# A change to a kernel

A Trainium2 kernel in raw Bass. Each change is traced through the code before it is run; then its result is given, and at the end why.

## The inputs

From the reference program:

~~~python
D_MODEL = 1024
BATCH = 1
SEQ = 256
DEPTH = 2
DEC_BATCH = 1
DEC_SEQ = 1024
PAST_LEN = 256
GRID_W = 64
EPS = 1e-6
ADA_CHUNKS = 6
DN_HEADS = 4
DN_DK = 128
DN_DV = 128
DN_CONV = 3
DN_CHUNK = 64
QK_WIDTH = DN_HEADS * DN_DK
V_WIDTH = DN_HEADS * DN_DV
POOL_WINDOWS = (2, 4, 8, 16)
POOL_GROUPS = 4
POOL_WIDTH = D_MODEL // 2
POOL_GW = POOL_WIDTH // POOL_GROUPS
OFF_Z = 2 * QK_WIDTH + V_WIDTH
OFF_AB = OFF_Z + V_WIDTH
OFF_POOL = OFF_AB + 4 * DN_HEADS
MIX0_IN = OFF_POOL + POOL_WIDTH
HY_WIDTH = D_MODEL
HY_ORDER = 2
HY_SHORT = 3
HY_EMB = 33
HY_BANDS = (HY_EMB - 1) // 2
HY_FFN = 64
HY_MAX_DECAY = math.log(1e-2) / 0.3
HY_MIN_DECAY = math.log(1e-2) / 1.5
FFN_HIDDEN = 2816
FFN_CONV = 3
kernel_name = 'hybrid_deltanet_pool_hyena_diffusion_step'
~~~

The reference program's inputs, by name, type and shape:

~~~text
x_prompt: float32 [1, 256, 1024]
x_sample: float32 [1, 1024, 1024]
state_l0_fwd: float32 [1, 4, 128, 128]
state_l0_bwd: float32 [1, 4, 128, 128]
c: float32 [1, 1024]
c_ctx: float32 [1024]
l0_ada_w: float32 [1024, 6144]
l0_ada_b: float32 [6144]
l0_norm1: float32 [1024]
l0_w_in: float32 [1024, 2576]
l0_dn_conv_w: float32 [3, 1536]
l0_dn_a_log: float32 [2, 4]
l0_dn_dt_bias: float32 [2, 4]
l0_dn_norm_w: float32 [128]
l0_pool_w: float32 [4, 128, 128]
l0_pool_scale: float32 [512]
l0_w_out: float32 [1024, 1024]
l0_norm2: float32 [1024]
l0_ffn_up: float32 [1024, 5632]
l0_ffn_conv_w: float32 [3, 3, 2816]
l0_ffn_conv_b: float32 [2816]
l0_ffn_down: float32 [2816, 1024]
l1_ada_w: float32 [1024, 6144]
l1_ada_b: float32 [6144]
l1_norm1: float32 [1024]
l1_w_in: float32 [1024, 3072]
l1_hy_short_w: float32 [3, 3072]
l1_hy_short_b: float32 [3072]
l1_hy_w1: float32 [33, 64]
l1_hy_b1: float32 [64]
l1_hy_w2: float32 [64, 64]
l1_hy_b2: float32 [64]
l1_hy_w3: float32 [64, 64]
l1_hy_b3: float32 [64]
l1_hy_w4: float32 [64, 4096]
l1_hy_freq: float32 [64]
l1_hy_bias: float32 [2, 1024]
l1_w_out: float32 [1024, 1024]
l1_norm2: float32 [1024]
l1_ffn_up: float32 [1024, 5632]
l1_ffn_conv_w: float32 [3, 3, 2816]
l1_ffn_conv_b: float32 [2816]
l1_ffn_down: float32 [2816, 1024]
final_norm: float32 [1024]
~~~

## The kernel

This version passes the check below. Parts that the changes do not touch are left out, as marked.

~~~python
import math
from contextlib import ExitStack
import concourse.bass as bass
import numpy as np
from concourse import mybir
F32 = mybir.dt.float32
F32R = mybir.dt.float32r
ALU = mybir.AluOpType
ACT = mybir.ActivationFunctionType
AX = mybir.AxisListType
P = 128
D = 1024
KD = D // P
NS, NP_ = 1024, 256
N = NS + NP_
NT = N // P
# ... lines 17 to 23 left out
KH = HIDDEN // P
# ... lines 25 to 47 left out
    sq = np.zeros((P, 8, P))
# ... lines 49 to 61 left out
    inv = np.zeros((4, N))
    for g, w in enumerate(WINDOWS):
        for a, n, _ in GROUPS:
# ... lines 65 to 79 left out
    lo, hi = math.log(1e-2) / 1.5, math.log(1e-2) / 0.3
# ... lines 81 to 115 left out
    def __init__(self, sem, names, rounds=1, before=0):
        self.sem, self.names, self.rounds, self.before = sem, list(names), rounds, before
        self.index = {s: i for i, s in enumerate(self.names)}
        assert len(self.index) == len(self.names)
        self.made = 0
    def at(self, step, round_=0):
        return self.before + round_ * len(self.names) + self.index[step] + 1
    def end(self):
        return self.before + self.rounds * len(self.names)
    def did(self, step, round_=0):
        self.made += 1
        assert self.before + self.made == self.at(step, round_), (self.names, step, round_, self.made)
        return self.sem, 1
def build(nc, A, OUT):
    with ExitStack() as ctx:
        def sem(name):
            return ctx.enter_context(nc.semaphore(name))
        pieces = []
        PS = ctx.enter_context(nc.psum_tensor("PS", [P, 8, 512], F32))
        PSF = PS[:, :, :].rearrange("p b n -> p (b n)")
        class Region:
            def __init__(self, a, b):
                self.a, self.b = a, b
            def take(self, *shape, dtype=F32):
                n = math.prod(shape)
                self.a = -(-self.a // 8) * 8
                assert self.a + n <= self.b, (self.a, n, self.b)
                pieces.append(nc.alloc_sbuf_tensor_at(f"piece{len(pieces)}", [P, n], dtype, offset=BASE + 4 * self.a))
                v = pieces[-1][:, :]
                self.a += n
                if len(shape) == 2:
                    v = v.rearrange("p (a b) -> p a b", b=shape[1])
                if len(shape) == 3:
                    v = v.rearrange("p (a b c) -> p a b c", b=shape[1], c=shape[2])
                return v
# ... lines 151 to 153 left out
        XT_AT, HT_AT, FIX_AT, W_AT = 0, KD * N, 3 * KD * N, 3 * KD * N + 1400
        XT = Region(XT_AT, HT_AT).take(KD, N)
        hr = Region(HT_AT, FIX_AT)
        (HH, HH32), (HL, _) = hr.half(KD, N), hr.half(KD, N)
        fix = Region(FIX_AT, W_AT)
        VC = fix.take(VTILES * P)
        ident = fix.take(P)
        ones = fix.take(P)
        MOD = fix.take(2, 48, 2)
        SCALE_A = fix.take(5, KD, 2)
        eps = fix.take(1)
        CS = fix.take(KD, 2)
        SEL = fix.take(2)
        def vec(name, i=0, n=1):
            return VC[:, VCOL[name] + i:VCOL[name] + i + n]
# ... lines 169 to 174 left out
        used = {}
        def steps(name, names, rounds=1):
            handle, before = used.get(name) or (sem(name), 0)
            s = Steps(handle, names, rounds, before)
            used[name] = handle, s.end()
            return s
        landings = {}
        class Landing:
            def __init__(self, name, count):
                self.sem, self.before = landings.get(name) or (sem(name), 0)
                landings[name] = self.sem, self.before + 16 * count
            def at(self, k):
                return self.sem, self.before + 16 * k
        def ended(eng, *which):
            for s in which:
                eng.wait_ge(s.sem, s.end())
        progs = {"sp": [], "pe": [], "ve": [], "ac": [], "po": []}
        def program(engine):
            def add(f):
                progs[engine].append(f)
                return f
            return add
# ... lines 197 to 227 left out
        def _(pe):
            pe.wait_ge(s_const, 32)
            pe.wait_ge(s_rows, 16 * nvec[0])
            for half in range(2):
                for t in range(3):
                    m = pe.transpose(PS[:, half, t * P:(t + 1) * P], VR[:, 3 * half + t, :], ident)
                m.then_inc(*pe0.did(f"turn{half}"))
        @program("ve")
        def _(ve):
            ve.memset(VR, 0.0).then_inc(*ve0.did("zero_rows"))
            ve.memset(eps, EPS).then_inc(*ve0.did("eps"))
            ve.wait_ge(s_cond, 32)
            ve.tensor_copy(CS.rearrange("p k j -> p j k"), CR).then_inc(*ve0.did("pair"))
            ve.memset(CW, 0.0).then_inc(*ve0.did("blank"))
            ve.wait_ge(s_const, 32)
            ve.tensor_reduce(SEL, ident.rearrange("p (g c) -> p c g", c=P // 4)[:, 0:2, :], AX.X, ALU.add).then_inc(*ve0.did("select"))
            ve.wait_ge(ac0.sem, ac0.at("silu"))
            ve.wait_ge(ve0.sem, ve0.at("blank"))
            ve.tensor_copy(CW[:, :, 0:2], CS).then_inc(*ve00.did("wide"))
        @program("ac")
        def _(ac):
            for half in range(2):
                ac.wait_ge(pe0.sem, pe0.at(f"turn{half}"))
                ac.activation(VC[:, half * 384:(half + 1) * 384], PS[:, half, 0:384], ACT.Copy)\
                    .then_inc(*ac0.did(f"cols{half}"))
            ac.wait_ge(ve0.sem, ve0.at("pair"))
            ac.activation(CS, CS, ACT.Silu).then_inc(*ac0.did("silu"))
# ... lines 255 to 265 left out
                    eng.wait_ge(pe.sem, pe.at("hi", t - slots))
# ... lines 267 to 269 left out
            def turn(eng, t):
                eng.wait_ge(s_x[t % slots], 16 * (t // slots + 1))
                for half, who in ((0, ve), (1, ac)):
                    if t >= len(pairs):
                        eng.wait_ge(who.sem, who.at(("lo", "hi")[half], t - len(pairs)))
                    for k in range(4):
                        kk = 4 * half + k
                        m = eng.transpose(PS[:, bank(t) + half, k * P:(k + 1) * P], XR[t % slots][:, kk * P:(kk + 1) * P], ident)
                    m.then_inc(*pe.did(("lo", "hi")[half], t))
            def low_channels(eng, t):
                eng.wait_ge(pe.sem, pe.at("lo", t))
                eng.tensor_copy(XT[:, 0:4, t * P:(t + 1) * P], PS[:, bank(t), :].rearrange("p (k t) -> p k t", t=P)).then_inc(*ve.did("lo", t))
                eng.wait_ge(ac.sem, ac.at("square", t))
                eng.tensor_reduce(SS[:, t:t + 1], SQX[t % 2], AX.X, ALU.add).then_inc(*ve.did("sum", t))
# ... lines 284 to 286 left out
                    eng.wait_ge(ve.sem, ve.at("sum", t - 2))
                eng.activation(SQX[t % 2], XR[t % slots], ACT.Square).then_inc(*ac.did("square", t))
                eng.wait_ge(pe.sem, pe.at("hi", t))
# ... lines 290 to 305 left out
        def _(sp):
            for n in range(NA):
                for t in ((0, 1, 2), (3, 4, 5), (6, 7), (8, 9))[n]:
                    x_fetch(sp, t)
                src = A["l0_ada_w"].rearrange("(p k) n -> p k n", k=KD)[:, :, n * 512:(n + 1) * 512]
                sp.dma_start(AW[n % RAWS], src).then_inc(s_aw[n % RAWS], 16)
        @program("ac")
        def _(ac):
            for n in range(NT):
                x_high(ac, n)
# ... lines 316 to 345 left out
                    ve.wait_ge(peT0.sem, peT0.at("turn", n - 2))
# ... lines 347 to 359 left out
            ve.tensor_copy(SCALE_A[:, 4], bcast(vec("final_norm", 0, 8), 2)).then_inc(*veM.did("last"))
        prev = [pe0, ve0, ve00, ac0, peA, peT0, veR, veM] + x_steps
        LO_ON_VE = (2, 5, 7)
        W_FREE, HL_END = (W_AT, W_AT + 3 * N), (FIX_AT - 3 * N, FIX_AT)
        def norm(prev, x_ready, squares, which, shift, early, order=range(KD)):
# ... lines 365 to 385 left out
            def _(eng):
                ended(eng, *prev)
                eng.wait_ge(poS.sem, poS.end())
                for t in range(NT):
                    m = eng.matmul(PS[:, 6, t:t + 1], SQ[0][:, t * P:(t + 1) * P], ones[:, 0:1], start=True, stop=True)
                m.then_inc(*pe.did("sum"))
                eng.wait_ge(ve.sem, ve.at("diag"))
                for b, (a, n) in enumerate(CHUNKS):
                    m = eng.matmul(PS[:, 3 + b, 0:n], ones, DIAG[:, a // P:(a + n) // P, :].rearrange("p t c -> p (t c)"), start=True, stop=True)
                m.then_inc(*pe.did("spread"))
# ... lines 396 to 405 left out
                eng.wait_ge(pe.sem, pe.at("sum"))
# ... lines 407 to 418 left out
                eng.wait_ge(ac2.sem, ac2.at("root"))
                eng.reciprocal(SS, SS).then_inc(*ve.did("inv"))
                eng.wait_ge(ve.sem, ve.at("inv"))
# ... lines 422 to 436 left out
            def _(eng):
                for k in range(1, KD):
                    eng.wait_ge(ac.sem, ac.at("sq", k))
                    if k > 1:
                        eng.wait_ge(poS.sem, poS.at(f"add{k - 1}"))
                    eng.tensor_tensor(SQ[0], SQ[0], slot(k), ALU.add).then_inc(*poS.did(f"add{k}"))
                early["po"](eng)
                for k in po_tiles:
                    eng.wait_ge(ac3.sem, ac3.at(f"hi{k}"))
                    eng.tensor_tensor(HL[:, k, :], T[k % 4], HH32[:, k, :], ALU.subtract).then_inc(*po.did(f"lo{k}"))
# ... lines 447 to 465 left out
            def _(eng):
                eng.wait_ge(ve.sem, ve.at("diag"))
                for b, (a, n) in enumerate(CHUNKS):
                    m = eng.matmul(PS[:, 3 + b, 0:n], ones, DIAG[:, a // P:(a + n) // P, :].rearrange("p t c -> p (t c)"), start=True, stop=True)
                m.then_inc(*pe.did("sum"))
# ... lines 471 to 485 left out
                eng.wait_ge(ac2.sem, ac2.at("root"))
                ended(eng, *prev)
                eng.reciprocal(SS, SS).then_inc(*ve.did("inv"))
                eng.wait_ge(ve.sem, ve.at("inv"))
# ... lines 490 to 504 left out
            def _(eng):
                early["po"](eng)
                for k in po_tiles:
                    eng.wait_ge(ac3.sem, ac3.at(f"hi{k}"))
                    eng.tensor_tensor(HL[:, k, :], T[k % 4], HH32[:, k, :], ALU.subtract).then_inc(*po.did(f"lo{k}"))
# ... lines 510 to 520 left out
                        eng.wait_ge(self.po.sem, self.po.at("lo", i - raws))
                        eng.wait_ge(self.ac.sem, self.ac.at("hi", i - raws))
# ... lines 523 to 530 left out
                        eng.wait_ge(self.pe.sem, self.pe.at("used", i - 2))
# ... lines 532 to 535 left out
                    eng.wait_ge(self.ac.sem, self.ac.at("hi", i))
# ... lines 537 to 539 left out
                    eng.wait_ge(self.po.sem, self.po.at("lo", i))
# ... lines 541 to 552 left out
        def mixer_even(before_norm, prev, h_ready, early):
# ... lines 554 to 618 left out
                    eng.wait_ge(peBt.sem, peBt.at("turn", h - 2))
                eng.activation(BR[h % 2], PS[:, 6 + h % 2, 0:256], ACT.Copy).then_inc(*acBr.did("rows", h))
            def modulation(eng):
                eng.wait_ge(peBt.sem, peBt.end())
                for layer, lo, hi, at in ((0, 4 * NA, 48, 0), (1, 0, 4, (48 - 4 * NA) // 4)):
                    for odd in range(2):
                        n = (hi - lo) // 4
                        out = MOD[:, layer, lo:hi].rearrange("p (a b c) j -> p a b c j", b=2, c=2)[:, :, odd]
                        bias = vec(f"l{layer}_ada_b", lo, hi - lo).rearrange("p (a b c) -> p a b c", b=2, c=2)[:, :, odd].unsqueeze(3).to_broadcast([P, n, 2, 2])
# ... lines 628 to 630 left out
                for i in range(1, 2):
                    layer, second = divmod(i, 2)
# ... lines 633 to 635 left out
                for i in range(1, 2):
                    layer, second = divmod(i, 2)
# ... lines 638 to 726 left out
                            eng.wait_ge(acN.sem, acN.at("sq", n))
# ... lines 728 to 768 left out
            def _(eng):
                ended(eng, *prev)
                eng.wait_ge(veZ.sem, veZ.end())
                for i, (kind, g, _) in enumerate(tiles):
# ... lines 773 to 776 left out
                    if 0 <= i - 7 < N_L2:
                        eng.wait_ge(peN.sem, peN.at("s", i - 7))
                        RB, before = RBS[i - 7], i - 8 if i == 14 else i - 9
# ... lines 780 to 790 left out
                    eng.wait_ge(pe.sem, pe.at("used", i))
# ... lines 792 to 823 left out
            def _(eng):
                ended(eng, *prev)
                for i in range(n_t):
                    if i >= 2:
                        ring.lo(eng, i)
            @program("ve")
            def _(eng):
# ... lines 831 to 833 left out
                for g, w in enumerate(WINDOWS):
                    eng.wait_ge(ac.sem, ac.at("p", g))
                    src = UPAD
                    for i in range(doubled[g]):
# ... lines 838 to 841 left out
                        dst, sh = (PA, PB)[i % 2], 1 << i
# ... lines 843 to 858 left out
                for i in range(12):
# ... lines 860 to 866 left out
                        eng.wait_ge(veN.sem, veN.at("inv", i - 3))
# ... lines 868 to 871 left out
                    for k in range(3):
                        wcol = vec("l0_dn_conv_w", 12 * k + pos[kind] + g)
                        src, dst = PAD[:, k:k + PADN - 2], CV[:, 1:PADN - 1]
# ... lines 875 to 903 left out
                eng.tensor_tensor(HL[:, 4 + g, :], PO[:, g, :], HH32[:, 4 + g, :], ALU.subtract).then_inc(*poP.did("lo", g))
# ... lines 905 to 935 left out
            def chunk(it, d):
                first, count = (0, NS // P) if it < NS // P else (NS // P, NP_ // P)
# ... lines 938 to 1041 left out
            def _(eng):
                ended(eng, *part1, *part2)
                eng.wait_ge(s_small, 64)
                for stage, d, it in SCHEDULE:
                    pe, ve, ac, po, bf, cc, c = pe_d[d], ve_d[d], ac_d[d], po_d[d], B[d], C[d], chunk(it, d)
                    v = int(stage[1:]) if stage[1:].isdigit() else 0
                    def tt(step, out, a, b, op):
# ... lines 1049 to 1190 left out
            def _(eng):
                ended(eng, *part3)
                eng.dma_start(ZT[:, :, NS:N], z_dram[:, :, NS:N].rearrange("h p n -> p h n")).then_inc(s_zb, 16)
                load_out(eng, 1)
                eng.dma_start(XT[:, HEADS:KD], spill[:, HEADS:KD]).then_inc(s_spill, 16)
                eng.wait_ge(poH.sem, poH.end())
                eng.dma_start(XT[:, 0:HEADS], spill[:, 0:HEADS]).then_inc(s_zb, 16)
                for i in range(2, KD):
                    load_out(eng, i)
            @program("pe")
            def _(eng):
                ended(eng, *part3)
                def out_step(i, k, first, last):
                    eng.wait_ge(*((poH.sem, poH.at("lo", k)) if k < HEADS else (poP.sem, poP.at("lo", k - 4))))
# ... lines 1205 to 1209 left out
                    eng.wait_ge(acH.sem, acH.at("sq", i))
# ... lines 1211 to 1221 left out
                first, last = HEADS, HEADS - 1
# ... lines 1223 to 1265 left out
            def _(eng):
# ... lines 1267 to 1269 left out
                    eng.wait_ge(acH.sem, acH.at("sq", i))
# ... lines 1271 to 1273 left out
                eng.wait_ge(veH.sem, veH.at("inv"))
# ... lines 1275 to 1278 left out
                def scale(i):
# ... lines 1280 to 1293 left out
                    eng.wait_ge(ring_out.pe.sem, ring_out.pe.at("used", i))
# ... lines 1295 to 1301 left out
            def _(eng):
                ended(eng, *part3)
                ring_out.lo(eng, 1)
                for i in range(HEADS):
                    eng.wait_ge(acHi.sem, acHi.at("hi", i))
                    eng.tensor_tensor(HL[:, i, :], OT[:, i, :], HH32[:, i, :], ALU.subtract).then_inc(*poH.did("lo", i))
                for i in range(2, KD):
                    ring_out.lo(eng, i)
            part4 = [peH, peHb, acH, acHr, acHi, veH, poH]
            def x_ready(eng, k):
                eng.wait_ge(veP.sem, veP.at("p", OUT_ORDER.index(k)))
            return x_ready, OUT_ORDER, part4 + [ring_out.pe, ring_out.ac, ring_out.po, veP]
        def project(weight, w_free, prev, layer, x_back):
            ring = weight_ring(Region(W_AT + 8 * N, ARENA), KD)
# ... lines 1316 to 1318 left out
            def _(eng):
                ended(eng, *w_free)
                for i in range(KD):
                    ring.load(eng, i, wv[:, :, i * P:(i + 1) * P], (KD, P))
            @program("pe")
            def _(eng):
                ended(eng, *prev)
                for i in range(KD):
                    ring.ready(eng, i)
                    if i >= 2:
                        eng.wait_ge(ve.sem, ve.at("p", i - 2))
                    wh, wl = ring.get(i, (KD, P))
                    for k in range(KD):
                        m = product(eng, 3 * (i % 2), (wh[:, k, :], wl[:, k, :]), (HH[:, k], HL[:, k]), k == 0, k == KD - 1)
                    m.then_inc(*ring.pe.did("used", i))
            @program("ac")
            def _(eng):
                ended(eng, *w_free)
                for i in range(KD):
                    ring.hi(eng, i)
            @program("po")
            def _(eng):
                for i in range(KD):
                    ring.lo(eng, i)
            @program("ve")
            def _(eng):
                ended(eng, *prev)
                eng.wait_ge(*x_back)
                for i in range(KD):
                    eng.wait_ge(ring.pe.sem, ring.pe.at("used", i))
                    for a, n, j in GROUPS:
                        at = 1536 * (i % 2) + a
                        eng.scalar_tensor_tensor(XT[:, i, a:a + n], PSF[:, at:at + n], MOD[:, layer, 16 + i, j:j + 1],
                                                 XT[:, i, a:a + n], ALU.mult, ALU.add).then_inc(*ve.did("sp"[j], i))
            def x_ready(eng, k):
                eng.wait_ge(ve.sem, ve.at("p", k))
# ... lines 1355 to 1361 stand in the diff
            CV = [r.take(N) for _ in range(2)]
            GRID = (ROWS + 2) * (GRID_W + 2)
            PAD = r.take(GRID + NP_ + 2)
            items = []
            for j in range(KH):
                items += [("a", j, 0), ("g", j, 0)]
                for g, tiles in enumerate(GROUPS_OF):
                    if j == min(tiles[-1] + (1 if len(tiles) == 3 else 2), KH - 1):
                        items += [("d", g, m) for m in range(4)]
            at = {it: i for i, it in enumerate(items)}
            ring = weight_ring(r, len(items), 1)
            early.update(ac=lambda eng: [ring.hi(eng, i, size(i)) for i in range(2)], po=lambda eng: [ring.lo(eng, i, size(i)) for i in range(2)])
            pe = ring.pe
            NQ, Q_CHUNK = (2 * KH, 4) if layer == 0 else (0, 0)
            if NQ:
                QW, QR = r.take(KD, P), [r.take(P) for _ in range(2)]
                assert r.a <= ARENA - 256
                peQ, peQt = steps("pe_ada", ["rows"], NQ), steps("pe_ada_turn", ["turn"], NQ)
# ... lines 1380 to 1384 left out
            ac = steps("ac_ffn", ["grid", "line", "gelu", "hi"], KH)
            veZ = steps("ve_zeroffn", ["pad"])
            ve = steps("ve_ffn", taps + ["hid"], KH)
            veD = steps("ve_resffn", ["s0", "p0", "s1", "p1"], 4 * len(GROUPS_OF))
            po = steps("po_ffn", ["lo"], KH)
            peD = steps("pe_down", ["half"], 4 * len(GROUPS_OF))
            upv = A[f"l{layer}_ffn_up"].rearrange("(k p) n -> p k n", p=P)
            down = A[f"l{layer}_ffn_down"]
            w_name, b_name = f"l{layer}_ffn_conv_w", f"l{layer}_ffn_conv_b"
            def shape(item):
                return (len(GROUPS_OF[item[1]]), 2 * P) if item[0] == "d" else (KD, P)
# ... lines 1396 to 1398 left out
            def _(eng):
                ended(eng, *before_norm)
                for i, (kind, j, m) in enumerate(items):
# ... lines 1402 to 1408 left out
                    if i and items[i - 1][0] in "ag" and NQ:
# ... lines 1410 to 1413 left out
                        eng.dma_start(QW, A["l1_ada_w"].rearrange("(p k) n -> p k n", k=KD)[:, :, at:at + P]).then_inc(s_aw[2], 16)
            def turn(eng, q):
                eng.wait_ge(acQ.sem, acQ.at("rows", q))
                at_ = P + 2 * (q // 2)
                eng.matmul(PS[:, 6 + q % 2, at_:at_ + 2], QR[q % 2], SEL, start=True, stop=True).then_inc(*peQt.did("turn", q))
            @program("pe")
            def _(eng):
                for i, (kind, j, mp) in enumerate(items):
# ... lines 1422 to 1431 left out
                    if kind in "ag":
                        for k in range(KD):
# ... lines 1434 to 1436 left out
                            if k == KD - 1:
                                m.then_inc(*pe.did("used", i))
# ... lines 1439 to 1449 left out
                    if mp == 0 and j == len(GROUPS_OF) - 1 and NQ:
                        turn(eng, NQ - 1)
                    if mp == 0:
                        eng.wait_ge(po.sem, po.at("lo", tiles[-1]))
                    before = [q for q in range(i) if items[q][0] in "ag"][-1]
                    rnd = 4 * j + mp
                    for half in range(2):
                        if items[i - 1][0] != "d":
                            eng.wait_ge(*((ac.sem, ac.at("line", items[before][1])) if half == 0 else (ve.sem, ve.at("hid", items[before][1]))))
                        else:
                            eng.wait_ge(veD.sem, veD.at(f"p{half}", rnd - 1))
                        for n, tl in enumerate(tiles):
                            (hh, _), (hl, _) = HIDS[tl % SLOTS]
                            cs = slice(half * P, (half + 1) * P)
# ... lines 1464 to 1466 left out
                    m.then_inc(*pe.did("used", i))
            @program("ac")
            def _(eng):
                ended(eng, *prev)
                eng.wait_ge(veZ.sem, veZ.end())
                for i, (kind, j, m) in enumerate(items):
                    if kind in "ag" and NQ:
                        q = quarter(kind, j)
                        eng.wait_ge(peQ.sem, peQ.at("rows", q))
                        if q >= 2:
                            eng.wait_ge(peQt.sem, peQt.at("turn", q - 2))
                        eng.activation(QR[q % 2], PS[:, 6 + q % 2, 0:P], ACT.Copy).then_inc(*acQ.did("rows", q))
                    if kind == "a":
                        eng.wait_ge(pe.sem, pe.at("used", i))
# ... lines 1481 to 1483 left out
                        eng.activation(inner, psum(0, NS).rearrange("p (r c) -> p r c", c=GRID_W), ACT.Copy).then_inc(*ac.did("grid", j))
                        eng.activation(PAD[:, GRID + 1:GRID + 1 + NP_], PSF[:, NS:N], ACT.Copy).then_inc(*ac.did("line", j))
                        ring.hi(eng, i + 2, size(i + 2))
                        eng.wait_ge(ve.sem, ve.at("line2", j))
                        eng.activation(CV[j % 2], CV[j % 2], ACT.Gelu_apprx_tanh).then_inc(*ac.did("gelu", j))
                    elif kind == "g":
                        ring.hi(eng, i + 2, size(i + 2))
# ... lines 1491 to 1501 stand in the diff
                        (_, hh), (hl, _) = HIDS[j % SLOTS]
                        eng.tensor_tensor(hl, CV[j % 2], hh, ALU.subtract).then_inc(*po.did("lo", j))
            @program("ve")
            def _(eng):
                ended(eng, *prev)
                eng.memset(PAD, 0.0).then_inc(*veZ.did("pad"))
                for i, (kind, j, mp) in enumerate(items):
                    if kind == "d" and j == len(GROUPS_OF) - 1 and mp == 0 and NQ:
                        eng.wait_ge(peQt.sem, peQt.end())
                        for odd in range(2):
                            out = MOD[:, 1, Q_CHUNK:48].rearrange("p (a b) j -> p a b j", b=2)[:, :, odd]
                            bias = vec("l1_ada_b", Q_CHUNK, NQ).rearrange("p (a b) -> p a b", b=2)[:, :, odd]
                            two = PS[:, 6 + odd, P:P + NQ].rearrange("p (a j) -> p a j", j=2)
                            eng.tensor_tensor(out, two, bcast(bias, 2), ALU.add).then_inc(*veQ.did(f"mod{odd}"))
# ... lines 1516 to 1520 left out
                        for i_ in (2, 3):
                            eng.tensor_tensor(SCALE_A[:, i_], SCALE_A[:, i_], bcast(vec(f"l1_norm{i_ - 1}", 0, 8), 2), ALU.mult).then_inc(*veQ.did(f"scale{i_}"))
                    if kind == "a":
# ... lines 1524 to 1526 left out
                            eng.wait_ge(po.sem, po.at("lo", j - 2))
                        eng.wait_ge(ac.sem, ac.at("line", j))
                        for k in range(9):
                            w = vec(w_name, k * KH + j)
                            src = grid[:, k // 3:k // 3 + ROWS, k % 3:k % 3 + GRID_W]
                            if k == 0:
                                eng.tensor_scalar(acc, src, w, vec(b_name, j), ALU.mult, ALU.add).then_inc(*ve.did("grid0", j))
# ... lines 1534 to 1536 left out
                        for k in range(3):
                            w = vec(w_name, (3 + k) * KH + j)
                            src, dst = PAD[:, GRID + k:GRID + k + NP_], CV[j % 2][:, NS:N]
                            if k == 0:
                                eng.tensor_scalar(dst, src, w, vec(b_name, j), ALU.mult, ALU.add).then_inc(*ve.did("line0", j))
                            else:
                                eng.wait_ge(ve.sem, ve.at(f"line{k - 1}", j))
                                eng.scalar_tensor_tensor(dst, src, w, dst, ALU.mult, ALU.add).then_inc(*ve.did(f"line{k}", j))
                    elif kind == "g":
                        eng.wait_ge(ac.sem, ac.at("gelu", j))
                        eng.wait_ge(pe.sem, pe.at("used", i))
                        eng.tensor_tensor(CV[j % 2], CV[j % 2], psum(3, N), ALU.mult).then_inc(*ve.did("hid", j))
                    else:
                        rnd = 4 * j + mp
                        for half in range(2):
                            eng.wait_ge(*((pe.sem, pe.at("used", i)) if half else (peD.sem, peD.at("half", rnd))))
                            mm = 2 * mp + half
                            for a, n, c in GROUPS:
                                at_ = 1536 * half + a
                                eng.scalar_tensor_tensor(XT[:, mm, a:a + n], PSF[:, at_:at_ + n], MOD[:, layer, 40 + mm, c:c + 1],
                                                         XT[:, mm, a:a + n], ALU.mult, ALU.add).then_inc(*veD.did("sp"[c] + str(half), rnd))
# ... lines 1558 to 1567 stand in the diff
        JOBS = [(c, order) for c in range(NCH) for order in range(2)]
        MAGIC = 1.5 * 2.0 ** 23
        TWO_PI_HI = 6.28125
        TWO_PI_LO = 2 * math.pi - TWO_PI_HI
        def row(ap, a, n):
            return ap[:, a:a + n, :].rearrange("p a c -> p (a c)")
        def pair(ap, a, b, n=1):
# ... lines 1575 to 1606 left out
        def unfold(eng, run, K, a, b, m, th, out, dst):
# ... lines 1608 to 1639 left out
        def mixer_hyena(before_norm, prev, h_ready, early):
# ... lines 1641 to 1652 left out
            PADN = N + 4
            ring_from = r.a
            ring_at, r.a = Region(r.a, r.a + 5 * 1024), r.a + 5 * 1024
            PAD, CV = r.take(PADN), [r.take(PADN) for _ in range(2)]
# ... lines 1657 to 1663 left out
            filt_dram = {"s": nc.dram_tensor("filters_s", (len(JOBS), P, 17, HC), F32, kind="Internal").ap(),
                         "p": nc.dram_tensor("filters_p", (len(JOBS), P, 5, HC), F32, kind="Internal").ap()}
# ... lines 1666 to 1680 left out
            for g in "sp":
                T = T_OF[g]
# ... lines 1683 to 1707 left out
            def wait_bank(eng, st, step, rnd):
                q = place[(id(st), step, rnd)]
                if q >= 2:
                    who, what, when = small[q - 2]
# ... lines 1712 to 1721 left out
            def _(eng):
# ... lines 1723 to 1737 left out
                for n in range(n_t + 1):
# ... lines 1739 to 1743 left out
                    if n in LEAF_AT:
                        f = LEAF_AT[n]
                        for q, (g, l) in enumerate(ALL_LEAVES):
                            if q == BEFORE_TURN:
                                store_tokens(n - 1)
                            buf, stored, _ = leaf_slot(f, g, l)
# ... lines 1750 to 1760 left out
                                eng.wait_ge(veF[g].sem, veF[g].at("bias", 2 * c - 1))
# ... lines 1762 to 1770 left out
            def _(eng):
# ... lines 1772 to 1782 left out
                def tap(f, g, b):
                    c, order = JOBS[f]
# ... lines 1785 to 1809 left out
                def turn(n):
                    eng.wait_ge(veW.sem, veW.at("c2", n))
                    for tt in range(NT):
                        at = 1 + tt * P + (2 if tt >= NS // P else 0)
                        m = eng.transpose(PS[:, 3 * (n % 2) + tt // 4, (tt % 4) * P:(tt % 4 + 1) * P], CV[n % 2][:, at:at + P], ident)
                    m.then_inc(*peT.did("t", n))
# ... lines 1816 to 1851 left out
            def _(eng):
# ... lines 1853 to 1860 left out
                def leaf(f, g, l):
# ... lines 1862 to 1865 left out
                    buf, stored, count = leaf_slot(f, g, l)
# ... lines 1867 to 1897 left out
                        eng.wait_ge(ring.pe.sem, ring.pe.at("used", n))
# ... lines 1899 to 1910 left out
            def _(eng):
                ended(eng, *prev)
                for n in range(2, n_t):
                    ring.lo(eng, n)
            @program("ve")
            def _(eng):
# ... lines 1917 to 1931 left out
                    eng.scalar_tensor_tensor(ARG[half], TMP[half], -TWO_PI_HI, ARG[half], ALU.mult, ALU.add).then_inc(*ve.did("hi", i))
                    eng.wait_ge(ve.sem, ve.at("hi", i))
                    if i >= 2:
                        eng.wait_ge(acM.sem, acM.at("sin", i - 2))
                    eng.scalar_tensor_tensor(red[half], TMP[half], -TWO_PI_LO, ARG[half], ALU.mult, ALU.add).then_inc(*ve.did("lo", i))
                    eng.wait_ge(ve.sem, ve.at("lo", i))
                    eng.tensor_scalar(red[half], red[half], 3.1415925, -3.1415925, ALU.min, ALU.max).then_inc(*ve.did("clamp", i))
                def taps(g, f):
                    ve, K, T, tn = veF[g], KB[g], TB[g], T_OF[g]
                    order = JOBS[f][1]
# ... lines 1942 to 1948 left out
                            eng.tensor_tensor(K[0:1, 0, :], K[0:1, 0, :], BIAS[0:1, order, :], ALU.add).then_inc(*ve.did("bias", f))
                            eng.wait_ge(ve.sem, ve.at("bias", f))
# ... lines 1951 to 1954 left out
                for n in range(n_t + 1):
# ... lines 1956 to 1962 left out
                    if n < n_t:
# ... lines 1964 to 1967 left out
                        for k in range(3):
                            wcol = vec("l1_hy_short_w", 24 * k + col)
                            src, dst = PAD[:, k:k + PADN - 2], CV[n % 2][:, 1:PADN - 1]
# ... lines 1971 to 2028 left out
            def wait_conv_bank(eng, g, k, kind, l):
# ... lines 2030 to 2034 left out
                elif k:
                    before = max(l_ for l_ in LEAVES[g] if bank_of(g, "i", l_) == bank_of(g, kind, l))
# ... lines 2037 to 2049 left out
                eng.wait_ge(ring.pe.sem, ring.pe.at("used", n_t - 2))
# ... lines 2051 to 2070 left out
            def start_tree(eng, k):
                c, order = QUEUE[k]
# ... lines 2073 to 2115 left out
            def _(eng):
# ... lines 2117 to 2121 left out
                def turn(k):
                    c = QUEUE[k][0]
                    for g in "ps":
                        eng.wait_ge(veU[g].sem, veU[g].at("gate", k))
                    for half in range(2):
                        if k == turns[-1]:
                            eng.wait_ge(veO.sem, veO.at(f"lo{half}", c - 1))
                        for tt in range(NT):
                            m = eng.transpose(PS[:, 3 * half + tt // 4, (tt % 4) * P:(tt % 4 + 1) * P], XB[k][:, tt, half * P:(half + 1) * P], ident)
                        m.then_inc(*peO.did(f"t{half}", c))
# ... lines 2132 to 2176 left out
            def _(eng):
                for rnd in range(nj):
                    for g in "ps":
                        K, T = KB2[rnd % 2][g], TB2[rnd % 2][g]
                        for a in LEAVES[g][::2]:
                            kr, ki, tr, ti = quarters(K, T, a)
                            eng.wait_ge(veC[g].sem, veC[g].at(taken(g, a + 1), rnd))
                            eng.tensor_tensor(kr, kr, ti, ALU.subtract).then_inc(*smC[g].did(f"re{a}", rnd))
                            eng.tensor_tensor(ki, ki, tr, ALU.add).then_inc(*smC[g].did(f"im{a}", rnd))
            @program("ve")
            def _(eng):
# ... lines 2188 to 2207 left out
                def gate(g, k, last, scale):
                    order = QUEUE[k][1]
                    dst = XB[k] if order else Z[k % 2]
# ... lines 2211 to 2213 left out
                    eng.scalar_tensor_tensor(row(dst, f, n), row(TB2[k % 2][g], 0, n), scale, row(XB[k], f, n), ALU.mult, ALU.mult).then_inc(*veU[g].did("gate", k))
                for k in range(nj):
# ... lines 2216 to 2222 left out
                    K, T, TP_ = KB2[k % 2]["s"], TB2[k % 2]["s"], TB2[k % 2]["p"]
# ... lines 2224 to 2231 left out
            done = [peO, acO, veO, veT] + [x[g] for x in (peZ, peI, acC, veC, smC, veU) for g in "sp"]
            x_ready, part3 = project(A["l1_w_out"], done, done, 1, (s_x, 32))
            return x_ready, done + part3
        before, early = prev, {}
        prev, h_ready = first_norm(prev, mod(0, 0), early)
        x_ready, order, prev = mixer_even(before, prev, h_ready, early)
        x_ready, prev = ffn_layer(0, x_ready, prev, order)
# ... lines 2239 to 2327 stand in the diff
        def _(eng):
            for f in progs["sp"]:
                f(eng)
        @block.tensor
        def _(eng):
            for f in progs["pe"]:
                f(eng)
        @block.vector
        def _(eng):
            for f in progs["ve"]:
                f(eng)
        @block.scalar
        def _(eng):
            for f in progs["ac"]:
                f(eng)
        @block.gpsimd
        def _(eng):
            for f in progs["po"]:
                f(eng)
_OUTS = {"y_prompt": (1, NP_, D), "y_sample": (1, NS, D), "new_f": (1, HEADS, P, P), "new_b": (1, HEADS, P, P)}
def kernel(**inputs):
# ... lines 2349 to 2351 left out
    arrays, A, OUT = {}, {}, {}
    for name, a in {**inputs, **constants()}.items():
        a = np.ascontiguousarray(a)
        arrays[f"in_{name}"] = a
        A[name] = nc.dram_tensor(f"in_{name}", a.shape, mybir.dt.from_np(a.dtype), kind="ExternalInput").ap()
    for name, shape in _OUTS.items():
        OUT[name] = nc.dram_tensor(f"out_{name}", shape, F32, kind="ExternalOutput").ap()
    build(nc, A, OUT)
    r = run_bass_kernel_spmd(nc, [arrays], core_ids=[0])
    return tuple(r.results[0][f"out_{name}"] for name in _OUTS)
~~~

## The check

Each version is built for the chip and then run in the instruction-level simulator with its race detector on. The run must end, and the outputs must be finite and agree with the reference within bounds. A version can fail by a data race, a semaphore race, a deadlock, NaN or inf, wrong values, a read of memory that it has not written, or a refusal by the build. The simulator fills memory that was never written with NaN and refuses most reads of bytes that still belong to an earlier tile.

## Change 1, to the kernel above

~~~diff
--- before.py
+++ after.py
@@ -1355,7 +1355,7 @@
             return x_ready, [ring.pe, ring.ac, ring.po, ve]
         GROUPS_OF = [list(range(3 * g, 3 * g + 3)) for g in range(6)] + [[18, 19], [20, 21]]
         SLOTS = 4
-        def conv_glu(layer, before_norm, prev, h_ready, early):
+        def conv_glu(layer, before_norm, prev, h_ready, early, tail=None):
             r = Region(W_AT, ARENA)
             HIDS = [(r.half(N), r.half(N)) for _ in range(SLOTS)]
             ring_at = r
@@ -1491,11 +1491,20 @@
                         eng.wait_ge(ve.sem, ve.at("hid", j))
                         eng.activation(HIDS[j % SLOTS][0][0], CV[j % 2], ACT.Copy).then_inc(*ac.did("hi", j))
                     else:
+                        if tail and j == len(GROUPS_OF) - 1 and m:
+                            if m == 1:
+                                eng.wait_ge(pe.sem, pe.at("used", at[("g", KH - 1, 0)]))
+                            for k in (2 * m - 2, 2 * m - 1):
+                                x_ready(eng, k)
+                                tail.square_and_gain(eng, k)
                         ring.hi(eng, i + 2, size(i + 2))
             @program("po")
             def _(eng):
                 ended(eng, *prev)
                 for i, (kind, j, m) in enumerate(items):
+                    if tail and kind == "d" and j == len(GROUPS_OF) - 1 and m:
+                        for k in (2 * m - 2, 2 * m - 1):
+                            tail.add(eng, k)
                     ring.lo(eng, i + 2, size(i + 2))
                     if kind == "g":
                         eng.wait_ge(ac.sem, ac.at("hi", j))
@@ -1558,10 +1567,10 @@
             def x_ready(eng, k):
                 eng.wait_ge(veD.sem, veD.at(f"p{k % 2}", 4 * (len(GROUPS_OF) - 1) + k // 2))
             return x_ready, [peD, ring.pe, ring.ac, ring.po, ac, veZ, ve, veD, po] + ([peQ, peQt, acQ, veQ] if NQ else [])
-        def ffn_layer(layer, x_ready, prev, order=range(KD)):
+        def ffn_layer(layer, x_ready, prev, order=range(KD), tail=None):
             before, early = prev, {}
             prev, h_ready = norm(prev, x_ready, W_FREE, 2 * layer + 1, mod(layer, 3), early, order)
-            return conv_glu(layer, before, prev, h_ready, early)
+            return conv_glu(layer, before, prev, h_ready, early, tail)
         T_OF = {"s": NS // P, "p": NP_ // P}
         FIRST = {"s": 0, "p": NS // P}
         LEAVES = {"s": range(8), "p": range(2)}
@@ -2239,89 +2248,105 @@
         before, early = prev, {}
         prev, h_ready = norm(prev, x_ready, HL_END, 2, mod(1, 0), early)
         x_ready, prev = mixer_hyena(before, prev, h_ready, early)
-        x_ready, prev = ffn_layer(1, x_ready, prev)
+        class FinalRows:
+            def __init__(self):
+                h = Region(HT_AT, FIX_AT)
+                self.SQ = [h.take(N) for _ in range(KD)]
+                self.ac = steps("ac_final_norm", ["sq", "gain"], KD)
+                self.po = steps("po_final_norm", [f"add{k}" for k in range(1, KD - 1)])
+            def square_and_gain(self, eng, k):
+                eng.activation(self.SQ[k], XT[:, k, :], ACT.Square).then_inc(*self.ac.did("sq", k))
+                eng.wait_ge(self.ac.sem, self.ac.at("sq", k))
+                eng.activation(XT[:, k, :], XT[:, k, :], ACT.Identity, bias=0.0, scale=vec("final_norm", k)).then_inc(*self.ac.did("gain", k))
+            def add(self, eng, k):
+                if k:
+                    eng.wait_ge(self.ac.sem, self.ac.at("sq", k))
+                    if k > 1:
+                        eng.wait_ge(self.po.sem, self.po.at(f"add{k - 1}"))
+                    eng.tensor_tensor(self.SQ[0], self.SQ[0], self.SQ[k], ALU.add).then_inc(*self.po.did(f"add{k}"))
+        final_rows = FinalRows()
+        x_ready, prev = ffn_layer(1, x_ready, prev, tail=final_rows)
         def store(prev, x_ready):
             r = Region(W_AT, ARENA)
-            OR = [r.take(D) for _ in range(4)]
-            GAIN, RS = r.take(D), r.take(NT)
-            h = Region(HT_AT, FIX_AT)
-            SQ = h.take(KD, N)
+            OR = [r.take(D) for _ in range(NT)]
+            RS = r.take(NT)
+            SQ, acn, poS = final_rows.SQ, final_rows.ac, final_rows.po
             pairs, SUMS = (0, 2, 4), 6
             EARLY = len(pairs)
+            PARTS = [(0, 4), (4, NT)]
             pe = steps("pe_out", ["lo", "hi"], NT)
             ve = steps("ve_out", ["lo"], NT)
             ac = steps("ac_out", ["hi"], NT)
-            po = steps("po_out", ["gain"], NT)
-            acn, acr = steps("ac_final_norm", ["sq"], KD), steps("ac_final_root", ["root"])
-            poS = steps("po_final_norm", [f"add{k}" for k in range(1, KD)])
-            pen, ven = steps("pe_final_norm", ["sum"]), steps("ve_final_norm", ["inv"])
-            s_gain = sem("gain_landed")
-            s_o = [sem(f"stored{i}") for i in range(len(OR))]
-            def wait_room(eng, t):
-                if t >= len(OR):
-                    eng.wait_ge(s_o[t % len(OR)], 16 * (t // len(OR)))
+            acr = steps("ac_final_root", [f"root{b}" for b in range(len(PARTS))])
+            pen = steps("pe_final_norm", [f"sum{b}" for b in range(len(PARTS))])
+            ven = steps("ve_final_norm", ["add"] + [f"inv{b}" for b in range(len(PARTS))])
+            s_o = sem("stored")
+            def sums(eng, b):
+                for tt in range(*PARTS[b]):
+                    m = eng.matmul(PS[:, SUMS + b, tt:tt + 1], SQ[0][:, tt * P:(tt + 1) * P], ones[:, 0:1], start=True, stop=True)
+                m.then_inc(*pen.did(f"sum{b}"))
+            def turn(eng, t, half):
+                for k in range(4):
+                    m = eng.transpose(PS[:, pairs[t % EARLY] + half, k * P:(k + 1) * P], XT[:, 4 * half + k, t * P:(t + 1) * P], ident)
+                m.then_inc(*pe.did(("lo", "hi")[half], t))
             @program("pe")
             def _(eng):
                 ended(eng, *prev)
+                eng.wait_ge(acn.sem, acn.at("gain", 3))
+                turn(eng, 0, 0)
+                eng.wait_ge(ven.sem, ven.at("add"))
+                sums(eng, 0)
+                eng.wait_ge(acn.sem, acn.end())
+                turn(eng, 0, 1)
+                for t in range(1, EARLY):
+                    for half in range(2):
+                        turn(eng, t, half)
+                sums(eng, 1)
+                for t in range(EARLY, NT):
+                    for half, who in ((0, ve), (1, ac)):
+                        eng.wait_ge(who.sem, who.at(("lo", "hi")[half], t - EARLY))
+                        turn(eng, t, half)
+            @program("ve")
+            def _(eng):
+                eng.wait_ge(acn.sem, acn.at("sq", KD - 1))
+                eng.wait_ge(poS.sem, poS.end())
+                eng.tensor_tensor(SQ[0], SQ[0], SQ[KD - 1], ALU.add).then_inc(*ven.did("add"))
                 for t in range(NT):
-                    if t == EARLY:
-                        eng.wait_ge(poS.sem, poS.end())
-                        for tt in range(NT):
-                            m = eng.matmul(PS[:, SUMS, tt:tt + 1], SQ[:, 0, tt * P:(tt + 1) * P], ones[:, 0:1], start=True, stop=True)
-                        m.then_inc(*pen.did("sum"))
-                    for half, who in ((0, ve), (1, ac)):
-                        if t >= EARLY:
-                            eng.wait_ge(who.sem, who.at(("lo", "hi")[half], t - EARLY))
-                        for k in range(4):
-                            m = eng.transpose(PS[:, pairs[t % EARLY] + half, k * P:(k + 1) * P], XT[:, 4 * half + k, t * P:(t + 1) * P], ident)
-                        m.then_inc(*pe.did(("lo", "hi")[half], t))
-            @program("ve")
-            def _(eng):
-                eng.wait_ge(acr.sem, acr.end())
-                eng.reciprocal(RS, RS).then_inc(*ven.did("inv"))
-                eng.wait_ge(ven.sem, ven.end())
-                eng.wait_ge(s_gain, 16)
+                    for b, (first, _) in enumerate(PARTS):
+                        if t == (0, 1)[b]:
+                            eng.wait_ge(acr.sem, acr.at(f"root{b}"))
+                            part = RS[:, slice(*PARTS[b])]
+                            eng.reciprocal(part, part).then_inc(*ven.did(f"inv{b}"))
+                        if t == first:
+                            eng.wait_ge(ven.sem, ven.at(f"inv{b}"))
+                    eng.wait_ge(pe.sem, pe.at("lo", t))
+                    eng.tensor_scalar(OR[t][:, 0:512], PS[:, pairs[t % EARLY], :], RS[:, t:t + 1], None, ALU.mult).then_inc(*ve.did("lo", t))
+            @program("ac")
+            def _(eng):
+                for k in (KD - 2, KD - 1):
+                    x_ready(eng, k)
+                    final_rows.square_and_gain(eng, k)
                 for t in range(NT):
-                    eng.wait_ge(pe.sem, pe.at("lo", t))
-                    wait_room(eng, t)
-                    eng.scalar_tensor_tensor(OR[t % len(OR)][:, 0:512], PS[:, pairs[t % EARLY], :], RS[:, t:t + 1], GAIN[:, 0:512], ALU.mult, ALU.mult)\
-                        .then_inc(*ve.did("lo", t))
-            @program("ac")
-            def _(eng):
-                for k in range(KD):
-                    x_ready(eng, k)
-                    eng.activation(SQ[:, k, :], XT[:, k, :], ACT.Square).then_inc(*acn.did("sq", k))
-                eng.wait_ge(pen.sem, pen.end())
-                eng.activation(RS, PS[:, SUMS, 0:NT], ACT.Sqrt, scale=1.0 / D, bias=eps).then_inc(*acr.did("root"))
-                eng.wait_ge(ven.sem, ven.end())
-                for t in range(NT):
+                    for b, (first, _) in enumerate(PARTS):
+                        if t == (0, 1)[b]:
+                            eng.wait_ge(pen.sem, pen.at(f"sum{b}"))
+                            eng.activation(RS[:, slice(*PARTS[b])], PS[:, SUMS + b, slice(*PARTS[b])], ACT.Sqrt, scale=1.0 / D, bias=eps).then_inc(*acr.did(f"root{b}"))
+                        if t == first:
+                            eng.wait_ge(ven.sem, ven.at(f"inv{b}"))
                     eng.wait_ge(pe.sem, pe.at("hi", t))
-                    wait_room(eng, t)
-                    eng.activation(OR[t % len(OR)][:, 512:1024], PS[:, pairs[t % EARLY] + 1, :], ACT.Identity, bias=0.0, scale=RS[:, t:t + 1])\
+                    eng.activation(OR[t][:, 512:1024], PS[:, pairs[t % EARLY] + 1, :], ACT.Identity, bias=0.0, scale=RS[:, t:t + 1])\
                         .then_inc(*ac.did("hi", t))
             @program("po")
             def _(eng):
-                for k in range(1, KD):
-                    eng.wait_ge(acn.sem, acn.at("sq", k))
-                    if k > 1:
-                        eng.wait_ge(poS.sem, poS.at(f"add{k - 1}"))
-                    eng.tensor_tensor(SQ[:, 0, :], SQ[:, 0, :], SQ[:, k, :], ALU.add).then_inc(*poS.did(f"add{k}"))
-                eng.wait_ge(s_gain, 16)
-                for t in range(NT):
-                    eng.wait_ge(ac.sem, ac.at("hi", t))
-                    out = OR[t % len(OR)][:, 512:1024]
-                    eng.tensor_tensor(out, out, GAIN[:, 512:1024], ALU.mult).then_inc(*po.did("gain", t))
+                final_rows.add(eng, KD - 2)
             @program("sp")
             def _(eng):
-                ended(eng, *prev)
-                eng.dma_start(GAIN, A["final_norm"].partition_broadcast(P)).then_inc(s_gain, 16)
                 for t in range(NT):
                     eng.wait_ge(ve.sem, ve.at("lo", t))
-                    eng.wait_ge(po.sem, po.at("gain", t))
+                    eng.wait_ge(ac.sem, ac.at("hi", t))
                     dst = OUT["y_sample"][0, t * P:(t + 1) * P, :] if t < NS // P else OUT["y_prompt"][0, t * P - NS:(t + 1) * P - NS, :]
-                    eng.dma_start(dst, OR[t % len(OR)]).then_inc(s_o[t % len(OR)], 16)
-                for i, done in enumerate(s_o):
-                    eng.wait_ge(done, 16 * len(range(i, NT, len(OR))))
+                    eng.dma_start(dst, OR[t]).then_inc(s_o, 16)
+                eng.wait_ge(s_o, 16 * NT)
         store(prev, x_ready)
         block = ctx.enter_context(nc.Block())
         @block.sync
~~~

### Trace

1. Hunks in order.
- `conv_glu` takes `tail=None`.
- ACT's "d" branch: for group 7 and m of 1 to 3 it squares and scales `XT` rows 2m-2 and 2m-1. Pool's loop adds the matching squares.
- `ffn_layer` forwards `tail`.
- `FinalRows`: `SQ[0..7]` at `HT_AT`, semaphores `ac_final_norm` (sq, gain, 8 rounds) and `po_final_norm` (add1 to add6). Only layer 1 gets it.
- `store`: ten `OR` tiles, `RS`, no `GAIN`. The sums split into (0,4) in bank 6 and (4,10) in bank 7, with the last add on VectorE. Pool's gain pass is gone, and one `stored` semaphore replaces four.

2. Names. Does `x_ready(eng, k)` in the ACT body resolve to the right function? Bodies are queued by `program` and called later in the block. By then `conv_glu` has executed its own `def x_ready`, a local of the same function, so the closure takes that one, on `veD`. `at` is the dict `at = {it: i ...}`; the printed ACT body assigns only `at_`-free names, and lines 1481 to 1483 are not shown. `m` and `j` are the loop variables in both ACT and Pool.

3. Item order. With KH = 22 (tiles run to 21), group 6 [18,19] and group 7 [20,21] both give min(...) = 21. The list therefore ends a21, g21, d6 m0..3, d7 m0..3. Group 7 is last, so no later item writes `XT`.

4. Can ACT touch an `XT` row before VectorE is finished with it?
- At m=1: k=0 waits `p0` of round 28 and k=1 waits `p1` of round 28. These are the final writes of rows 0 and 1, made by item d7 m0.
- At m=3: k=4 and 5 wait on round 30.
- In `store`: k=6 and 7 wait on round 31.

The `s` columns are incremented before `p` on the same VectorE semaphore, so the count for `p` includes them. Each row has its last writer before it.

5. `SQ` lies over `HH`, because `hr` starts at `HT_AT` and its first half is (KD, N), the same 10240 words. In layer 1's FFN the TensorE readers of `HH` are the up-projection matmuls of "a" and "g" items. ACT waits `pe.at("used", at[("g", KH - 1, 0)])` before its first square. The Trainium skill states that matmuls complete in program order, so all earlier readers are covered. Pool's `HL` subtractions, which read `HH32`, precede the matmuls that consume `HL`. `SQ[6]` and `SQ[7]` come later on ACT and inherit that wait.

6. Does the in-place gain spoil the square? `square_and_gain` squares `XT`, waits for `sq`, then writes `XT`. The square reads ungained data, which the norm needs. `vec("final_norm", k)` is one [P,1] column of `VC`, the vector already used for `SCALE_A[:, 4]`. Channel k*128+p sits at partition p in row k, which matches `XT[:, k, :]`. A pointer scale with `Identity` and bias 0.0 is the form already used for `OR`.

7. Step counters. ACT increments sq0, gain0, ..., sq7, gain7, so sq k = 2k+1 and gain 3 = 8, end 16. The order is k 0 to 5 in `conv_glu`, then 6 and 7 in `store`, which satisfies the assert in `did`. Pool: add(0) does nothing, add1 at m=1, add2 and 3 at m=2, add4 and 5 at m=3, add6 in `store`: six increments for six names. Add1 waits for value 3, which includes sq0. Each later add waits for its predecessor, which the GPSIMD-to-GPSIMD case needs for shared `SQ[0]`.

8. Could the new waits form a cycle with the weight ring? At d7 m=1 ACT waits for VectorE on m=0, which waits for TensorE `used` on m=0. The hi part of item i+2 is issued on ACT at item i, so m=0 and m=1 have both hi and lo already (issued at d6 m=2 and m=3). Pool at m=1 waits sq1, then issues lo for m=3; TensorE needs that only at m=3. ACT at m=2 needs m=1, which is likewise ready. At m=3 both need m=2, issued at m=0. Nothing waits on its own successor.

9. TensorE in `store`. `ended(eng, *prev)` covers `veD`, the ring and `ac`, `po` of the FFN, so banks 0 to 7 are free.
- `turn(0,0)` reads rows 0 to 3 after gain3.
- `sums(0)` waits `ven` add.
- `turn(0,1)` waits `acn.end()`.
- t=1 and 2 fill banks 2 to 5 with no further wait, then `sums(1)` runs.
- t=3 reuses banks 0 and 1 after lo 0 and hi 0; t=9 also uses banks 0 and 1, after lo 6 and hi 6.

VectorE reads even banks and ACT odd ones. ACT reads bank 6 after sum0 while the later sums go to bank 7, so no bank × quadrant is shared at once. The sums are single start/stop matmuls, and clearing bits leaves the data of neighbouring columns.

10. Last add: VectorE waits sq7 (15) and `poS.end()`, then writes `SQ[0]`. TensorE's second sums are later on its own queue and so are also after it. `SQ` columns 0:512 and 512:1280 cover N.

11. `RS` ordering. At t=0 ACT waits sum0 and writes `RS[0:4]`; VectorE waits root0, inverts, and both wait inv0. At t=1 ACT waits sum1 and writes `RS[4:10]`; VectorE inverts after root1. Readers t=1 to 3 use other bytes. At t=4 both wait inv1. Does sum1 depend on t=1 evacuation? No: TensorE reaches it with turns 1 and 2 unguarded, so no deadlock. The `ven` order add, inv0, inv1 matches its names.

12. `OR` and `RS` overlay FFN buffers (`HIDS`, `CV`). First writes are root0 and lo0, each after a TensorE step that follows `ended(prev)`. Ten separate `OR` tiles remove every reuse, so dropping `wait_room` loses nothing. Space: 10250 words from `W_AT`; `HIDS` alone takes 10240 there and is followed by `CV`, `PAD` and the ring, so it fits.

13. Stores: sync waits lo t and hi t, which together write all 1024 columns. `stored` is waited only at 160, the total, so partial completions cannot satisfy it. The removed sync `ended(prev)` guarded the `GAIN` load, now gone. `tensor_scalar(..., None, ALU.mult)` has an fp32 PSUM input and a [P,1] SBUF scalar; the Trainium skill allows one PSUM tensor input. Whether `op1` may be omitted is not printed, and nothing shows otherwise.

14. Weighing. No fault follows from the printed lines. The riskiest access is ACT squaring into `HH` bytes during the down projection; the wait on `used` of g21 closes it, and the `XT` overwrite is closed by `x_ready`. The forecast is a pass, with a small remainder for hidden lines.

Verdict before the run: it passes the check (chance of passing: 88 in 100).

### Result

The version passed the check. It also gave the right result on a Trainium2 chip.

## Why change 1 passed

A near version failed with a data race:

~~~text
PsumBankConflict: PSUM bank conflict (core 0): PE WRITE(PS) and the earlier Activation READ(PS) both use PSUM bank 6, partitions 0-31, and nothing orders them: the earlier instruction is Activation instruction #1533 and engine PE is only synchronized with Activation instructions through #1532.
Prior Instruction I-31164 : ACT Activation wait:S[pe_final_norm]>=1 out=[dt.float32@piece239_288_set:[[10, 128], [1, 4]]] in=[dt.float32@PS_set+3072:[[4096, 128], [1, 4]], dt.float32@piece8_57_set:[[1, 128], [1, 1]], 0.0009765625, 0] func=ActivationFunctionType.Sqrt  update:S[ac_final_root]++1
[cut]
~~~

From that version to this one:

~~~diff
--- before.py
+++ after.py
@@ -2284,5 +2284,5 @@
             def sums(eng, b):
                 for tt in range(*PARTS[b]):
-                    m = eng.matmul(PS[:, SUMS, tt:tt + 1], SQ[0][:, tt * P:(tt + 1) * P], ones[:, 0:1], start=True, stop=True)
+                    m = eng.matmul(PS[:, SUMS + b, tt:tt + 1], SQ[0][:, tt * P:(tt + 1) * P], ones[:, 0:1], start=True, stop=True)
                 m.then_inc(*pen.did(f"sum{b}"))
             def turn(eng, t, half):
@@ -2331,5 +2331,5 @@
                         if t == (0, 1)[b]:
                             eng.wait_ge(pen.sem, pen.at(f"sum{b}"))
-                            eng.activation(RS[:, slice(*PARTS[b])], PS[:, SUMS, slice(*PARTS[b])], ACT.Sqrt, scale=1.0 / D, bias=eps).then_inc(*acr.did(f"root{b}"))
+                            eng.activation(RS[:, slice(*PARTS[b])], PS[:, SUMS + b, slice(*PARTS[b])], ACT.Sqrt, scale=1.0 / D, bias=eps).then_inc(*acr.did(f"root{b}"))
                         if t == first:
                             eng.wait_ge(ven.sem, ven.at(f"inv{b}"))
~~~

It holds because the two parts of the row sums go to different PSUM banks. `sums` writes `PS[:, SUMS + b, tt:tt + 1]`: bank 6 for columns 0 to 3, bank 7 for columns 4 to 9.

ACT's first `Sqrt` waits only for `sum0`, then reads bank 6. TensorE never waits for that read before `sums(eng, 1)`. Its last wait on ACT before then is `acn.end()`, met by the last gain, which precedes root0 in ACT's program.

In the near version both parts used `PS[:, SUMS, ...]`. The message shows ACT #1533 waiting `pe_final_norm` >= 1, reading four columns at offset 3072 (6 × 512, bank 6) and updating `ac_final_root`: root0. TensorE was synchronized only through #1532, likely that last gain. The writing matmul is not named; it is likely the first of `sums(eng, 1)`.

The columns were disjoint, but the rule goes by bank and 32-partition quadrant. The message applies it ("both use PSUM bank 6, partitions 0-31"), and the Trainium skill's PSUM page says that a different address in the same bank and quadrant still collides. With `SUMS + b` in both the write and the read, root0 reads bank 6 while the later sums fill bank 7, and root1 reads bank 7 only after `sum1`.

The trace in hindsight. The forecast was right. Step 9 decided it: "ACT reads bank 6 after sum0 while the later sums go to bank 7" is exactly the difference from the near version. The last step ranked another access as riskiest, but that one is closed too.

One reason in step 7 is wrong: the GPSIMD-to-GPSIMD case concerns partitions that a different core wrote, and every add here takes whole tiles from partition 0, so each core reads back only its own partitions of `SQ[0]`. The waits between the adds are there, so the conclusion of that step stands. No other false step was found.

Steps 2, 5 and 12 rest partly on left-out lines, among them the body of `half`. The result settles step 13's doubt: `tensor_scalar` with `None` and one operation builds and gives right values in the simulator, and the version was also right on a chip.

To carry over. When one PSUM reduction is split so that an engine reads the first part while TensorE still writes the second, check that the parts lie in different banks or that a wait orders the read before the write; disjoint columns of one bank do not separate them.
